# Filler matmuls on the tensor engine around the attention start and the norm boundaries of a four-layer hybrid DiT kernel

A Trainium2 kernel in raw Bass, reviewed for correctness before it was run.

## The reference

~~~python
import math
import jax, jax.numpy as jnp
from jax import lax
import numpy as np
D_MODEL = 1024
BATCH = 1
SEQ = 256
DEPTH = 4
GRID_W = 64
CTX_LEN = 256
N_MIXERS = 3
N_HEADS = 16
HEAD_DIM = D_MODEL // N_HEADS
WIN_H = 8
WIN_W = 16
CONV_W = 3
POOL_WINDOWS = (2, 4, 8, 16)
N_POOL_GROUPS = len(POOL_WINDOWS)
POOL_GC = D_MODEL // N_POOL_GROUPS
D_FF = ((8 * D_MODEL // 3 + 255) // 256) * 256
N_MOD = 6
EPS = 1e-6
N_LAYERS_A = (DEPTH + 2) // 3
N_LAYERS_B = (DEPTH + 1) // 3
N_LAYERS_C = DEPTH // 3
kernel_name = "hybrid_natten_shortconv_pool_dit"
def rms_norm(x, g):
    xf = x.astype(jnp.float32)
    y = xf * lax.rsqrt(jnp.mean(xf * xf, axis=-1, keepdims=True) + EPS)
    return (y * g.astype(jnp.float32)).astype(x.dtype)
def modulate(h, shift, scale):
    return h * (1 + scale) + shift
def swiglu(h, w1, w3, w2):
    return (jax.nn.silu(h @ w1) * (h @ w3)) @ w2
def neighbourhood_attention(hx, hc, w_qkv, w_o, rpb, need_ctx_out):
    B, N, D = hx.shape
    L = hc.shape[1]
    rows = N // GRID_W
    kh = min(WIN_H, rows)
    scale = HEAD_DIM ** -0.5
    qkv = (hx @ w_qkv).reshape(B, rows, GRID_W, 3, N_HEADS, HEAD_DIM)
    q = qkv[:, :, :, 0] * scale
    k = qkv[:, :, :, 1]
    v = qkv[:, :, :, 2]
    qkv_c = (hc @ w_qkv).reshape(B, L, 3, N_HEADS, HEAD_DIM)
    q_c = qkv_c[:, :, 0] * scale
    k_c = qkv_c[:, :, 1]
    v_c = qkv_c[:, :, 2]
    qc = np.arange(GRID_W)[:, None]
    kc = np.arange(GRID_W)[None, :]
    col_start = np.clip(qc - WIN_W // 2, 0, GRID_W - WIN_W)
    col_mask = (kc >= col_start) & (kc < col_start + WIN_W)
    dc_idx = np.clip(kc - qc, -(WIN_W - 1), WIN_W - 1) + (WIN_W - 1)
    rpb_cols = rpb.astype(jnp.float32)[:, :, dc_idx]
    def row_block(r):
        start = jnp.clip(r - kh // 2, 0, rows - kh)
        k_band = lax.dynamic_slice_in_dim(k, start, kh, axis=1)
        v_band = lax.dynamic_slice_in_dim(v, start, kh, axis=1)
        q_r = lax.dynamic_index_in_dim(q, r, axis=1, keepdims=False)
        dr_idx = start + jnp.arange(kh) - r + (WIN_H - 1)
        bias = jnp.take(rpb_cols, dr_idx, axis=1).transpose(0, 2, 1, 3)
        s_lat = jnp.einsum('bqhd,brkhd->bhqrk', q_r, k_band).astype(jnp.float32) + bias[None]
        s_lat = jnp.where(col_mask[None, None, :, None, :], s_lat, -jnp.inf)
        s_lat = s_lat.reshape(B, N_HEADS, GRID_W, kh * GRID_W)
        s_ctx = jnp.einsum('bqhd,blhd->bhql', q_r, k_c).astype(jnp.float32)
        p = jax.nn.softmax(jnp.concatenate([s_lat, s_ctx], axis=-1), axis=-1).astype(v.dtype)
        o = jnp.einsum('bhqk,bkhd->bqhd', p[..., :kh * GRID_W],
                       v_band.reshape(B, kh * GRID_W, N_HEADS, HEAD_DIM))
        o = o + jnp.einsum('bhql,blhd->bqhd', p[..., kh * GRID_W:], v_c)
        return o
    o = lax.map(row_block, jnp.arange(rows))
    yx = o.transpose(1, 0, 2, 3, 4).reshape(B, N, D) @ w_o
    yc = None
    if need_ctx_out:
        s = jnp.einsum('blhd,bmhd->bhlm', q_c, k_c).astype(jnp.float32)
        p = jax.nn.softmax(s, axis=-1).astype(v_c.dtype)
        yc = jnp.einsum('bhlm,bmhd->blhd', p, v_c).reshape(B, L, D) @ w_o
    return yx, yc
def dwconv3_centred(u, w):
    up = jnp.pad(u, ((0, 0), (1, 1), (0, 0)))
    return up[:, :-2] * w[0] + up[:, 1:-1] * w[1] + up[:, 2:] * w[2]
def short_conv_mixer(h, w_in, conv_w, w_out):
    gb, gc, val = jnp.split(h @ w_in, 3, axis=-1)
    return (gb * dwconv3_centred(gc * val, conv_w)) @ w_out
def multiscale_pool_mixer(h, w_grp, ch_scale):
    B, N, D = h.shape
    hf = h.astype(jnp.float32)
    cs = jnp.concatenate([jnp.zeros((B, 1, D), jnp.float32), jnp.cumsum(hf, axis=1)], axis=1)
    t = np.arange(N)
    outs = []
    for g, win in enumerate(POOL_WINDOWS):
        lo = np.maximum(t - win // 2, 0)
        hi = np.minimum(t + win // 2, N)
        cnt = (hi - lo).astype(np.float32)
        sl = slice(g * POOL_GC, (g + 1) * POOL_GC)
        mean = (cs[:, hi, sl] - cs[:, lo, sl]) / cnt[None, :, None]
        outs.append(mean - hf[..., sl])
    pooled = jnp.stack(outs, axis=2).astype(h.dtype)
    y = jnp.einsum('bngc,gcd->bngd', pooled, w_grp).reshape(B, N, D)
    return y * ch_scale
def setup_inputs(seed: int = 0) -> dict:
    key = jax.random.key(seed)
    ks = jax.random.split(key, 20)
    D, F = D_MODEL, D_FF
    f32 = jnp.float32
    def nrm(k, shape, s):
        return jax.random.normal(k, shape, f32) * s
    return {
        "x": nrm(ks[0], (BATCH, SEQ, D), 1.0),
        "c": nrm(ks[1], (BATCH, D), 1.0),
        "ctx": nrm(ks[2], (BATCH, CTX_LEN, D), 1.0),
        "c_ctx": nrm(ks[3], (D,), 1.0),
        "adaln_w": nrm(ks[4], (DEPTH, D, N_MOD * D), 0.5 * D ** -0.5),
        "adaln_b": nrm(ks[5], (DEPTH, N_MOD * D), 0.02),
        "norm_mix_g": 1.0 + nrm(ks[6], (DEPTH, D), 0.05),
        "norm_ffn_g": 1.0 + nrm(ks[7], (DEPTH, D), 0.05),
        "ffn_w1": nrm(ks[8], (DEPTH, D, F), D ** -0.5),
        "ffn_w3": nrm(ks[9], (DEPTH, D, F), D ** -0.5),
        "ffn_w2": nrm(ks[10], (DEPTH, F, D), F ** -0.5),
        "na_w_qkv": nrm(ks[11], (N_LAYERS_A, D, 3 * D), D ** -0.5),
        "na_w_o": nrm(ks[12], (N_LAYERS_A, D, D), D ** -0.5),
        "na_rpb": nrm(ks[13], (N_LAYERS_A, N_HEADS, 2 * WIN_H - 1, 2 * WIN_W - 1), 0.2),
        "sc_w_in": nrm(ks[14], (N_LAYERS_B, D, 3 * D), D ** -0.5),
        "sc_conv_w": nrm(ks[15], (N_LAYERS_B, CONV_W, D), CONV_W ** -0.5),
        "sc_w_out": nrm(ks[16], (N_LAYERS_B, D, D), D ** -0.5),
        "pool_w": nrm(ks[17], (N_LAYERS_C, N_POOL_GROUPS, POOL_GC, POOL_GC), POOL_GC ** -0.5),
        "pool_scale": 1.0 + nrm(ks[18], (N_LAYERS_C, D), 0.1),
        "final_g": 1.0 + nrm(ks[19], (D,), 0.05),
    }
def reference(x, c, ctx, c_ctx, adaln_w, adaln_b, norm_mix_g, norm_ffn_g, ffn_w1, ffn_w3, ffn_w2,
              na_w_qkv, na_w_o, na_rpb, sc_w_in, sc_conv_w, sc_w_out, pool_w, pool_scale, final_g):
    silu_c = jax.nn.silu(c)
    silu_cc = jax.nn.silu(c_ctx)
    for layer in range(DEPTH):
        kind = layer % N_MIXERS
        j = layer // N_MIXERS
        need_ctx_out = layer < DEPTH - 1
        mx = jnp.split((silu_c @ adaln_w[layer] + adaln_b[layer])[:, None, :], N_MOD, axis=-1)
        mc = jnp.split(silu_cc @ adaln_w[layer] + adaln_b[layer], N_MOD, axis=-1)
        hx = modulate(rms_norm(x, norm_mix_g[layer]), mx[0], mx[1])
        if kind == 0 or need_ctx_out:
            hc = modulate(rms_norm(ctx, norm_mix_g[layer]), mc[0], mc[1])
        if kind == 0:
            yx, yc = neighbourhood_attention(hx, hc, na_w_qkv[j], na_w_o[j], na_rpb[j], need_ctx_out)
        elif kind == 1:
            yx = short_conv_mixer(hx, sc_w_in[j], sc_conv_w[j], sc_w_out[j])
            yc = short_conv_mixer(hc, sc_w_in[j], sc_conv_w[j], sc_w_out[j]) if need_ctx_out else None
        else:
            yx = multiscale_pool_mixer(hx, pool_w[j], pool_scale[j])
            yc = multiscale_pool_mixer(hc, pool_w[j], pool_scale[j]) if need_ctx_out else None
        x = x + mx[2] * yx
        hx = modulate(rms_norm(x, norm_ffn_g[layer]), mx[3], mx[4])
        x = x + mx[5] * swiglu(hx, ffn_w1[layer], ffn_w3[layer], ffn_w2[layer])
        if need_ctx_out:
            ctx = ctx + mc[2] * yc
            hc = modulate(rms_norm(ctx, norm_ffn_g[layer]), mc[3], mc[4])
            ctx = ctx + mc[5] * swiglu(hc, ffn_w1[layer], ffn_w3[layer], ffn_w2[layer])
    return rms_norm(x, final_g)
_drawn_inputs = setup_inputs
def setup_inputs(seed=0):
    import zlib
    import numpy as np
    out = dict(_drawn_inputs(seed))
    spreads = {}
    factors = {'na_rpb': 8.0}
    for name, (base, spread) in spreads.items():
        noise = np.random.default_rng([zlib.crc32(name.encode()), seed]).standard_normal(out[name].shape)
        drawn = base * np.exp(spread * noise) if base else spread * noise
        out[name] = __import__('jax').numpy.asarray(drawn.astype(out[name].dtype))
    for name, factor in factors.items():
        out[name] = (out[name] * factor).astype(out[name].dtype)
    return out
~~~

## The kernel before

This version passed the check below.

Parts that the change does not touch are left out, as marked.

~~~python
from contextlib import ExitStack
from typing import NamedTuple
import numpy as np
import concourse.bass as bass
from concourse import mybir
F32 = mybir.dt.float32
F32R = mybir.dt.float32r
ALU = mybir.AluOpType
ACT = mybir.ActivationFunctionType
AXX = mybir.AxisListType.X
P = 128
EPS = 1e-6
GRID_W = 64
WIN_W = 16
CONV_W = 3
POOL_WINDOWS = (2, 4, 8, 16)
N_MOD = 6
BIG = 3.0e38
UC = 256
AC = 512
PAD = 8
class Phase(NamedTuple):
# ... lines 23 to 35 left out
def sections(ph):
    total = ph.units // 2
    cuts = sorted({0, min(ph.ada_iters, total), total - 1, total})
    for a, b in zip(cuts, cuts[1:]):
        yield a, b - a, a < ph.ada_iters, a == total - 1
def iterate(eng, first, count, body):
    if count == 1:
        body(first)
    else:
        with eng.Fori(first, first + count) as i:
            body(i)
def plan(kt, ff_tiles, depth, n_tok, n_lat):
# ... lines 48 to 59 left out
    for layer in range(depth):
# ... lines 61 to 64 left out
        if kind == 0:
            add("q", layer, wide, kt, tok, fresh=True, ada_iters=own, ada_group=4)
            add("k", layer, wide, kt, n_tok, ada_iters=own, ada_group=6)
            add("v", layer, wide, kt, n_tok, ada_iters=own, ada_group=8)
            add("wo", layer, wide, kt, tok, ada_iters=own, ada_group=10)
        elif kind == 1:
            add("conv", layer, 2 * wide, kt, tok, fresh=True)
            add("gateb", layer, wide, kt, tok, chunks=wide)
            add("scout", layer, wide, kt, tok)
# ... lines 74 to 78 left out
        per.append(nxt * (groups - sum(per)))
        add("up", layer, tiles[0], kt, tok, per[0], layer + 1, 0, tiles[0] // 2, fresh=True)
        add("down", layer, 2 * wide, tiles[0] // 2, tok, per[1], layer + 1, per[0])
        add("up", layer, tiles[1], kt, tok, per[2], layer + 1, per[0] + per[1], tiles[1] // 2,
# ... lines 83 to 85 left out
def build(nc, x, c, ctx, c_ctx, adaln_w, adaln_b, norm_mix_g, norm_ffn_g, ffn_w1, ffn_w3, ffn_w2,
          na_w_qkv, na_w_o, na_rpb, sc_w_in, sc_conv_w, sc_w_out, pool_w, pool_scale, final_g, out):
    _, SEQ, D = x.shape
    CTX = ctx.shape[1]
    DEPTH = adaln_w.shape[0]
    FF = ffn_w1.shape[2]
    HEADS, DR, DC = na_rpb.shape[1:]
    KT = D // P
    TOK = SEQ + CTX
    ROWS = SEQ // GRID_W
    HD = D // HEADS
    SCALE = float(HD) ** -0.5
    FT = FF // P
    NC = N_MOD * KT
    AG = AC // P
    assert (SEQ, CTX, HD, DEPTH, DR // 2 + 1) == (256, 256, 64, 4, 8) and ROWS <= 8 and FF % UC == 0
    phases = plan(KT, FT, DEPTH, TOK, SEQ)
    following = dict(zip(range(len(phases)), phases[1:]))
    HALF = phases[[p.name for p in phases].index("up")].units
# ... lines 105 to 111 left out
    xT = new("xT", [KT, TOK])
    hhi = new("hhi", [KT, TOK], F32R)
    hlo_at = place[0]
    hlo = new("hlo", [KT, TOK], F32R)
# ... lines 116 to 130 left out
    PW = SEQ + 2 * PAD
# ... lines 132 to 135 left out
    PG = 2 * D // AC
# ... lines 137 to 140 left out
    TR = 3
# ... lines 142 to 170 left out
    pair = [nc.alloc_psum_tensor(f"pair{p}", [P, 2, 512], F32) for p in range(2)]
    sbank = [pair[0][:, 0, :], pair[0][:, 1, :], pair[1][:, 0, :], pair[1][:, 1, :]]
    ptb = [nc.alloc_psum_tensor(f"ptb{p}", [P, 512], F32) for p in range(2)]
    adap = nc.alloc_psum_tensor("adap", [P, 512], F32)
    ssp = nc.alloc_psum_tensor("ssp", [P, 512], F32)
    obank = [adap, ssp]
    psP = [pair[p][:, :, :] for p in range(2)]
    V_B = 0
    V_GM = DEPTH * NC
    V_GF = V_GM + DEPTH * KT
    V_CW = V_GF + DEPTH * KT
    V_PS = V_CW + CONV_W * KT
    V_FG = V_PS + KT
    V_C = V_FG + KT
    V_END = V_C + 2 * KT
# ... lines 186 to 202 left out
    def sem(name):
        return nc.alloc_semaphore(name)
# ... lines 205 to 229 left out
    def norm_tokens(r):
        return SEQ if r >= 2 * DEPTH - 1 else TOK
    ATT = [layer for layer in range(DEPTH) if layer % 3 == 0]
    JOBS = {layer: (2 * SEQ // P if layer == DEPTH - 1 else 2 * TOK // P) for layer in ATT}
    JBASE = {layer: sum(KT * JOBS[m] for m in ATT if m < layer) for layer in ATT}
# ... lines 235 to 239 left out
    def finals(ph):
        return ph.name in ("wo", "scout", "pool") or (ph.name == "down" and ph.tile0 > 0)
    def norm_of(ph):
        return 2 * ph.layer + (2 if ph.name == "down" else 1)
    def pair_base(r):
# ... lines 245 to 247 left out
    def pools(r):
        return r % 2 == 0 and (r // 2) % 3 == 2 and r < 2 * DEPTH
    def cols(s):
        return slice(s * SEQ, (s + 1) * SEQ)
# ... lines 252 to 288 left out
    with nc.Block() as block:
        @block.sync
        def _(sp):
# ... lines 292 to 326 left out
            for k, ph in enumerate(phases):
                nxt = following.get(k)
                for first, count, ada, last in sections(ph):
                    def body(i):
                        for par in range(2):
# ... lines 332 to 335 left out
                            if ada:
                                load_ada(ph, i, par)
                    iterate(sp, first, count, body)
                if ph.name == "v":
                    biases(ph.layer)
# ... lines 341 to 344 left out
        @block.gpsimd
        def _(pool):
            links = [0]
            def link(ins):
                links[0] += 1
                ins.then_inc(pool_c, 1)
                pool.wait_ge(pool_c, links[0])
            link(nc.gpsimd.memset(ident[:, :], 0.0))
            nc.gpsimd.affine_select(out=ident[:, :], in_=ident[:, :], compare_op=ALU.not_equal, fill=1.0,
                                    base=0, pattern=[[-1, P]], channel_multiplier=1).then_inc(consts, 1)
            nc.gpsimd.memset(ones[:, :], 1.0).then_inc(consts, 1)
            nc.gpsimd.memset(epst[:, :], EPS).then_inc(consts, 1)
            pool.wait_ge(consts, 3)
            link(nc.gpsimd.memset(flip[:, :], 0.0))
            for p0 in range(0, P, GRID_W):
                m = flip[p0:p0 + GRID_W, :]
                ins = nc.gpsimd.affine_select(out=m, in_=m, compare_op=ALU.not_equal, fill=1.0,
                                              base=-(p0 + GRID_W - 1), pattern=[[1, P]], channel_multiplier=1)
                ins.then_inc(consts, 1)
                pool.wait_ge(consts, 4 + p0 // GRID_W)
            link(nc.gpsimd.memset(mask[:, :], 0.0))
            hw = WIN_W // 2
            for p0 in range(0, P, GRID_W):
                m = mask[p0:p0 + GRID_W, 0:GRID_W - WIN_W]
                link(nc.gpsimd.affine_select(out=m, in_=m, compare_op=ALU.is_ge, fill=-BIG,
                                             base=hw - (GRID_W - 1), pattern=[[1, GRID_W - WIN_W]],
                                             channel_multiplier=1))
                m = mask[p0:p0 + GRID_W, WIN_W:GRID_W]
                link(nc.gpsimd.affine_select(out=m, in_=m, compare_op=ALU.is_ge, fill=-BIG,
                                             base=GRID_W - 1 + hw - 1 - WIN_W,
                                             pattern=[[-1, GRID_W - WIN_W]], channel_multiplier=-1))
            for g, win in enumerate(POOL_WINDOWS):
                hw = win // 2
                for e in range(hw):
                    nc.gpsimd.memset(ratio[:, g, e:e + 1], win / (e + hw))
                for e in range(1, hw):
                    nc.gpsimd.memset(ratio[:, g, 2 * PAD - e:2 * PAD - e + 1], win / (e + hw))
            wide_mask = mask[:, :].unsqueeze(1).to_broadcast([P, 2 * ROWS, GRID_W])
            def widest_sums():
                r = [q for q in range(2 * DEPTH) if pools(q)][0]
                pool.wait_ge(hh_done, KT * (r + 1))
                pool.wait_ge(pads_ready, 1)
                window_sums(len(POOL_WINDOWS) - 1, nc.gpsimd, link).then_inc(sums_ready, 1)
            for a, layer in enumerate(ATT):
                J, B = JOBS[layer], JBASE[layer]
                def masks(j, start):
                    for par in range(2):
                        pool.wait_ge(bias_in[par], (j + (a * KT + 1)) * 16 * ROWS)
                        if not start:
                            pool.wait_ge(nm_done, j * J + (B - J + par * (J // 2) + 2))
                        elif a:
                            pool.wait_ge(nm_done, B)
                        nc.gpsimd.tensor_tensor(
                            biasm[:, par, :, :].rearrange("p q (r c) -> p (q r) c", c=GRID_W),
                            braw[:, par, :, :].rearrange("p q (r c) -> p (q r) c", c=GRID_W),
                            wide_mask, ALU.add).then_inc(bias_ready, 1)
                masks(0, True)
                with pool.Fori(1, KT) as j:
                    masks(j, False)
                if a == 0:
                    widest_sums()
        @block.tensor
        def _(pe):
            mm, tp = nc.tensor.matmul, nc.tensor.transpose
            def reduce_ada(ph, i):
                a = i * 2 + (ph.ada_unit0 + 1)
                pe.wait_ge(ada_ops, a * 8 + 8)
                for s in range(2):
                    for t in range(AG):
                        col = (i + ph.ada_group) * AG + (s * NC + t)
                        ins = mm(adap[:, bass.ds(col, 1)], acc[:, s, t * P:(t + 1) * P], ones[:, 0:1],
                                 start=True, stop=True)
                ins.then_inc(ada_reduced, 1)
            def source(ph, kt, par):
                n = slice(0, ph.tokens)
                if ph.name == "down":
                    t = par * ph.slabs + kt
                    return uhi[:, t, n], ulo[:, t, n]
                if ph.name == "scout":
                    return yhi[:, kt, n], ylo[:, kt, n]
                return hhi[:, kt, n], hlo[:, kt, n]
            def slab_wait(ph, i, par, kt):
                if ph.fresh and par == 0:
                    r = 2 * ph.layer + (1 if ph.name == "up" else 0)
                    pe.wait_ge(h_done, h_base(r) + kt + 1)
                elif ph.name == "scout" and par == 0 and kt % 2 == 0:
                    pe.wait_ge(u_done, ph.chunk0 - KT // 2 + kt // 2 + 1)
                elif ph.name == "down" and (par * ph.slabs + kt) % 2 == 0 or ph.name == "down" and kt == 0:
                    chunks = (HALF if ph.tile0 == 0 else FT - HALF) // 2
                    pe.wait_ge(u_done, ph.chunk0 - chunks + (par * ph.slabs + kt) // 2 + 1)
            def unit(ph, i, par, start, reduced=None):
                n = i * 2 + (ph.unit0 + par)
                if ph.name == "pool":
                    pe.wait_ge(u_done, ph.chunk0 + 2 * i + par + 1)
                pe.wait_ge(lo_done, n + 1)
                if not (isinstance(i, int) and n < 2):
                    pe.wait_ge(drained[par], i + ph.unit0 // 2)
                out = pair[par]
                if ph.name == "v":
                    for tt in range(ph.tokens // P):
                        t = slice(tt * P, (tt + 1) * P)
                        o = out[:, tt // 2, tt % 2 * UC:(tt % 2 + 1) * UC]
                        for kt in range(ph.slabs):
                            mm(o, hhi[:, kt, t], whi[:, par, kt, :], start=kt == 0, stop=False)
                            mm(o, hlo[:, kt, t], whi[:, par, kt, :], start=False, stop=False)
                            ins = mm(o, hhi[:, kt, t], wlo[:, par, kt, :], start=False,
                                     stop=kt == ph.slabs - 1)
                        if reduced and tt == 0:
                            reduce_ada(*reduced)
                    ins.then_inc(pe_done, 1)
                    return
                for kt in range(ph.slabs):
                    if start:
                        slab_wait(ph, i, par, kt)
                    k0 = 2 * (2 * i + par) if ph.name == "pool" else 0
                    a, b = source(ph, k0 + kt, par)
                    for m in range(2):
                        w = slice(m * P, (m + 1) * P)
                        o = out[:, m, 0:ph.tokens]
                        mm(o, whi[:, par, kt, w], a, start=kt == 0, stop=False)
                        mm(o, whi[:, par, kt, w], b, start=False, stop=False)
                        ins = mm(o, wlo[:, par, kt, w], a, start=False, stop=kt == ph.slabs - 1)
                    if reduced and kt == 1:
                        reduce_ada(*reduced)
                ins.then_inc(pe_done, 1)
            def sum_squares(r):
                n = norm_tokens(r)
                pe.wait_ge(acc_done, 7 * (r + 1))
                mm(ssp[:, 0:n], ones[:, :], acc2[:, 0, 0:n], start=True, stop=False)
                mm(ssp[:, 0:n], ones[:, :], acc2[:, 1, 0:n], start=False, stop=False)
                for m in range(2):
                    pe.wait_ge(sq_done, KT * r + KT - 1 + m)
                    ins = mm(ssp[:, 0:n], ones[:, :], sq[:, m, 0:n], start=False, stop=m == 1)
                ins.then_inc(ss_done, 1)
            def attention(layer):
                J, B = JOBS[layer], JBASE[layer]
                NJ = J * KT
                last_v = [p for p in phases if p.name == "v" and p.layer == layer][0]
                uses = (last_v.unit0 + last_v.units) // 2
                pe.wait_ge(drained[0], uses)
                pe.wait_ge(drained[1], uses)
                def scores(t):
                    p, qt = job(layer, t % J)
                    j, f = t // J, slice(HD * p, HD * (p + 1))
                    w = width(qt)
                    if t >= 4:
                        pe.wait_ge(p_done, B + t - 3)
                    mm(sbank[t % 4][:, TOK - w:TOK], qT[f, j, qt * P:(qt + 1) * P], kT[f, j, TOK - w:TOK],
                       start=True, stop=True).then_inc(s_done, 1)
                def turn(t):
                    _, qt = job(layer, t % J)
                    pe.wait_ge(p_done, B + t + 1)
                    if t >= 2:
                        pe.wait_ge(pt_done, B + t - 1)
                    for k in range(width(qt) // P):
                        ins = tp(ptb[t % 2][:, k * P:(k + 1) * P], prob[:, t % 4, k * P:(k + 1) * P],
                                 ident[:, :])
                    ins.then_inc(tr_done, 1)
                def values(t):
                    p, qt = job(layer, t % J)
                    j = t // J
                    n = width(qt) // P
                    pe.wait_ge(pt_done, B + t + 1)
                    if t >= 2:
                        pe.wait_ge(o_done, B + t - 1)
                    if j >= 1 and t % J < 2:
                        pe.wait_ge(ot_free, 2 * (KT * ATT.index(layer) + j) - 1 + t % J)
                    c0 = (2 * j + p) * HD
                    for k in range(n):
                        ins = mm(obank[t % 2][:, 0:HD], ptsb[:, t % 2, k * P:(k + 1) * P],
                                 vt[:, TOK // P - n + k, c0:c0 + HD], start=k == 0, stop=k == n - 1)
                    ins.then_inc(pv_done, 1)
                def turn_out(j):
                    pe.wait_ge(o_done, B + J * (j + 1))
                    n = J // 4
                    for half in range(2):
                        for k in range(n):
                            ins = mm(obank[half][:, k * P:(k + 1) * P], otok[:, half * n + k, :], flip[:, :],
                                     start=True, stop=True)
                        ins.then_inc(ot_done, 1)
                scores(0)
                scores(1)
                scores(2)
                for t in range(NJ + 1):
                    if t + 3 < NJ:
                        scores(t + 3)
                    if t < NJ:
                        turn(t)
                    if t % J == 1 and t > J:
                        turn_out(t // J - 1)
                    if t >= 1:
                        values(t - 1)
                turn_out(KT - 1)
            pe.wait_ge(consts, 5)
            pe.wait_ge(small_in, 16 * len(small_parts))
            for t in range(3):
                n = min(P, V_END - t * P)
                ins = tp(ptb[0][:, t * P:t * P + n], stage[0:n, t, :], ident[0:n, 0:n])
            ins.then_inc(vt_done, 1)
            def turn_x(kt):
                if kt >= 4:
                    pe.wait_ge(x_init, kt - 3)
                for tt in range(TOK // P):
                    ins = tp(sbank[kt % 4][:, tt * P:(tt + 1) * P], xtok[:, tt, kt * P:(kt + 1) * P],
                             ident[:, :])
                ins.then_inc(xtr_done, 1)
            def first_ada(g):
                pe.wait_ge(apro_in[g], 16)
                if g >= 2:
                    pe.wait_ge(arow_done, g - 1)
                for kt in range(KT):
                    ins = mm(ptb[g % 2][0:2, :], sc[:, kt, :], apro[g][:, kt, :], start=kt == 0,
                             stop=kt == KT - 1)
                ins.then_inc(apro_done, 1)
            def turn_ada(g):
                pe.wait_ge(arow_done, g + 1)
                for t in range(AG):
                    col = g * AG + t
                    ins = tp(adap[:, col:col + NC + 1:NC], arow[0:2, g % 2, t * P:(t + 1) * P], ident[0:2, 0:2])
                ins.then_inc(arow_out, 1)
            pe.wait_ge(x_in[0], 16)
            pe.wait_ge(x_in[1], 16)
            for kt in range(KT // 2):
                turn_x(kt)
            pe.wait_ge(silu_done, 1)
            first_ada(0)
            for kt in range(KT // 2, KT):
                turn_x(kt)
            first_ada(1)
            turn_ada(0)
            first_ada(2)
            turn_ada(1)
            sum_squares(0)
            first_ada(3)
            turn_ada(2)
            turn_ada(3)
            owed = None
            for ph in phases:
                if ph.name == "wo":
                    pe.wait_ge(ot_free, 2 * KT * (ATT.index(ph.layer) + 1))
                total = ph.units // 2
                cuts = sorted({0, 1, total, min(ph.ada_iters + 1, total)})
                for first, end in zip(cuts, cuts[1:]):
                    def body(i):
                        if first == 0:
                            reduced = owed
                        else:
                            reduced = (ph, i - 1) if first <= ph.ada_iters else None
                        unit(ph, i, 0, first == 0, reduced)
                        unit(ph, i, 1, first == 0)
                    iterate(pe, first, end - first, body)
                owed = (ph, total - 1) if ph.ada_iters == total else None
                if owed and ph.name in ("v", "wo"):
                    reduce_ada(*owed)
                    owed = None
                if ph.name == "v":
                    attention(ph.layer)
                if finals(ph):
                    sum_squares(norm_of(ph))
            for t in range(SEQ // P):
                for kt in range(KT):
                    if t == 0:
                        pe.wait_ge(t_done, KT * 2 * DEPTH + kt + 1)
                    ins = tp(sbank[2 * t + kt // 4][:, kt % 4 * P:(kt % 4 + 1) * P],
                             fin[:, kt, t * P:(t + 1) * P], ident[:, :])
                ins.then_inc(fin_tr, 1)
        @block.scalar
        def _(act):
            go = nc.scalar.activation
            def split_hi(ph, i, par):
                n = i * 2 + (ph.unit0 + par)
                act.wait_ge(raw_in[par], (i + (ph.unit0 // 2 + 1)) * 16)
                if not (isinstance(i, int) and n < 2):
                    act.wait_ge(pe_done, n - 1)
                go(whi[:, par, 0:ph.slabs, :], raw[:, par, 0:ph.slabs, :], ACT.Copy).then_inc(hi_done, 1)
            def square(r, i, m, n):
                if not (isinstance(i, int) and i == 0):
                    act.wait_ge(acc_done, i * 2 + (7 * r + m))
                elif r:
                    act.wait_ge(ss_done, r)
                go(sq[:, m, 0:n], xT[:, i * 2 + m, 0:n], ACT.Square).then_inc(sq_done, 1)
            def drain(ph, i, par):
                n = ph.tokens
                u = i * 2 + par
                nn = i * 2 + (ph.unit0 + par)
                src = pair[par][:, :, 0:n]
                if ph.name in ("q", "k"):
                    act.wait_ge(pe_done, nn + 1)
                    if ph.name == "k":
                        go(kT[:, bass.ds(u * 2, 2), 0:n], src, ACT.Copy).then_inc(drained[par], 1)
                        return
                    for m in range(2):
                        first = pair[par][:, m, GRID_W - 1:GRID_W]
                        turned = bass.AP(first.tensor, first.offset,
                                         [list(first.ap[0]), [GRID_W, n // GRID_W], [-1, GRID_W]])
                        ins = go(qT[:, u * 2 + m, 0:n].rearrange("p (r c) -> p r c", c=GRID_W), turned,
                                 ACT.Copy, scale=SCALE)
                    ins.then_inc(drained[par], 1)
                elif ph.name == "v":
                    act.wait_ge(pe_done, nn + 1)
                    go(vt[:, :, bass.ds(u * UC, UC)],
                       pair[par][:, :, :].rearrange("p a (b c) -> p (a b) c", c=UC), ACT.Copy)\
                        .then_inc(drained[par], 1)
                elif ph.name == "up" and par == 0:
                    act.wait_ge(pe_done, nn + 1)
                    act.wait_ge(drained[1], i + ph.unit0 // 2)
                    go(gs[:, :, 0:n], src, ACT.Silu).then_inc(drained[par], 1)
                elif ph.name == "conv" and par == 0:
                    act.wait_ge(pe_done, nn + 1)
                    act.wait_ge(drained[1], i + ph.unit0 // 2)
                    go(gs[:, :, 0:n], src, ACT.Copy).then_inc(drained[par], 1)
            def chunk_hi(dst, n, ready, count):
                act.wait_ge(ready, count)
                go(dst, tb[:, :, 0:n], ACT.Copy).then_inc(uhi_done, 1)
            def pool_hi(g):
                chunk_hi(hhi[:, 2 * g:2 * g + 2, :], TOK, tb_ready, g + 1)
            def root(r):
                n = norm_tokens(r)
                act.wait_ge(ss_done, r + 1)
                if r:
                    act.wait_ge(t_done, KT * r)
                go(rstd[:, 0:n], ssp[:, 0:n], ACT.Sqrt, bias=epst[:, 0:1], scale=1.0 / D).then_inc(sd_done, 1)
            def norm(r):
                n = norm_tokens(r)
                layer, mix = r // 2, r % 2 == 0
                if r == 2 * DEPTH:
                    return
                for kt in range(KT):
                    act.wait_ge(t_done, KT * r + kt + 1)
                    for s in range(n // SEQ):
                        bias = modv[:, layer % 2, s, (0 if mix else 3) * KT + kt:(0 if mix else 3) * KT + kt + 1]
                        if mix and layer % 3 == 2:
                            dst = hp[:, 2 * kt + s, PAD:PAD + SEQ]
                        else:
                            dst = hhi[:, kt, cols(s)]
                        ins = go(dst, tr[:, kt % TR, cols(s)], ACT.Identity, bias=bias)
                    ins.then_inc(hh_done, 1)
            def attention(layer):
                J, B = JOBS[layer], JBASE[layer]
                a = ATT.index(layer)
                def exps(j, idx, start):
                    _, qt = job(layer, idx)
                    w = width(qt)
                    t = j * J + (B + idx)
                    act.wait_ge(nm_done, t + 1)
                    if not (start and idx < 4):
                        act.wait_ge(tr_done, t - 3)
                    if not start:
                        act.wait_ge(o_done, t - J + 1)
                    go(prob[:, idx % 4, 0:w], sbank[idx % 4][:, TOK - w:TOK], ACT.Exp,
                       bias=nmx[:, idx:idx + 1], accum_out=rsum[:, idx:idx + 1]).then_inc(p_done, 1)
                def copy_turned(j, idx, start):
                    _, qt = job(layer, idx)
                    t = j * J + (B + idx)
                    act.wait_ge(tr_done, t + 1)
                    if not (start and idx < 2):
                        act.wait_ge(pv_done, t - 1)
                    go(ptsb[:, idx % 2, 0:width(qt)], ptb[idx % 2][:, 0:width(qt)], ACT.Copy)\
                        .then_inc(pt_done, 1)
                def out_hi(j):
                    n = J // 4 * P
                    for half in range(2):
                        act.wait_ge(ot_done, j * 2 + (2 * KT * a + half + 1))
                        go(hhi[:, j, half * n:(half + 1) * n], obank[half][:, 0:n], ACT.Copy)\
                            .then_inc(ot_hi, 1)
                def tile(j, start):
                    for idx in range(J):
                        exps(j, idx, start)
                        if idx:
                            copy_turned(j, idx - 1, start)
                        elif not start:
                            copy_turned(j - 1, J - 1, False)
                        if idx == 1 and not start:
                            out_hi(j - 1)
                tile(0, True)
                with act.Fori(1, KT) as j:
                    tile(j, False)
                copy_turned(KT - 1, J - 1, False)
                out_hi(KT - 1)
            for src, t, r0, n in small_parts:
                act.dma_start(stage[r0:r0 + n, t, :], src).then_inc(small_in, 16)
            act.wait_ge(vt_done, 1)
            go(vecs[:, 0:V_END], ptb[0][:, 0:V_END], ACT.Copy).then_inc(vecs_done, 1)
            act.wait_ge(vecs_done, 1)
            go(sc[:, :, :], vecs[:, V_C:V_END].rearrange("p (s k) -> p k s", s=2), ACT.Silu)\
                .then_inc(silu_done, 1)
            def copy_rows(g):
                act.wait_ge(apro_done, g + 1)
                if g >= 2:
                    act.wait_ge(arow_out, g - 1)
                go(arow[0:2, g % 2, :], ptb[g % 2][0:2, :], ACT.Copy).then_inc(arow_done, 1)
            for kt in range(KT):
                act.wait_ge(x_init, kt + 1)
# ... lines 738 to 747 left out
            for k, ph in enumerate(phases):
                nxt = following.get(k)
                for first, count, ada, last in sections(ph):
                    def body(i):
                        for par in range(2):
# ... lines 753 to 765 left out
                            if finals(ph):
# ... lines 767 to 770 left out
                                else:
                                    continue
                                r = norm_of(ph)
                                act.wait_ge(xt_done, q + pair_base(r) + 1)
                                square(r, q, 0, ph.tokens)
                                act.wait_ge(drained[par], i + (ph.unit0 // 2 + 1))
                                square(r, q, 1, ph.tokens)
                    iterate(act, first, count, body)
                if ph.name == "v":
                    attention(ph.layer)
                if finals(ph):
                    r = norm_of(ph)
                    root(r)
                    norm(r)
# ... lines 785 to 792 left out
        def _(dve):
# ... lines 794 to 853 left out
            def scales(r):
                if r == 2 * DEPTH:
                    return
                layer, mix = r // 2, r % 2 == 0
# ... lines 858 to 867 left out
            def norm(r):
# ... lines 869 to 871 left out
                def tr_free(kt):
                    if kt >= TR and pools(r):
                        dve.wait_ge(hh_done, KT * r + kt - TR + 1)
                    elif kt >= TR and r < 2 * DEPTH:
                        dve.wait_ge(h_done, h_base(r) + kt - TR + 1)
                def scaled(kt):
                    tr_free(kt)
                    for s in range(streams):
                        a = vecs[:, V_FG + kt:V_FG + kt + 1] if r == 2 * DEPTH else moda[:, s, kt:kt + 1]
                        dst = fin[:, kt, :] if r == 2 * DEPTH else tr[:, kt % TR, cols(s)]
                        ins = stt(out=dst, in0=xT[:, kt, cols(s)], scalar=a, in1=rstd[:, cols(s)],
                                  op0=ALU.mult, op1=ALU.mult)
                    ins.then_inc(t_done, 1)
                def low(kt):
# ... lines 886 to 888 left out
                    for s in range(streams):
                        c0 = (0 if mix else 3) * KT + kt
                        ins = stt(out=hlo[:, kt, cols(s)], in0=tr[:, kt % TR, cols(s)],
                                  scalar=modv[:, layer % 2, s, c0:c0 + 1],
                                  in1=hhi[:, kt, cols(s)].bitcast(F32), op0=ALU.add, op1=ALU.subtract)
                    ins.then_inc(h_done, 1)
                for kt in range(KT + 1):
                    if kt < KT:
                        scaled(kt)
                    if kt and r < 2 * DEPTH:
                        low(kt - 1)
            def pooled_tiles(ph, g):
# ... lines 901 to 914 left out
                stt(out=tb[:, :, :].rearrange("p m (s t) -> p (m s) t", s=2), in0=sums, scalar=1.0 / win,
                    in1=hp[:, 4 * g:4 * g + 4, PAD:PAD + SEQ], op0=ALU.mult, op1=ALU.subtract)\
                    .then_inc(tb_ready, 1)
                chunk_lo(ph.chunk0 + g, hhi[:, 2 * g:2 * g + 2, :], hlo[:, 2 * g:2 * g + 2, :], TOK)
            def attention(layer):
                J, B = JOBS[layer], JBASE[layer]
# ... lines 921 to 950 left out
                def out_lo(j):
                    n = J // 4 * P
                    for half in range(2):
                        dve.wait_ge(ot_hi, j * 2 + (2 * KT * a + half + 1))
                        c0 = half * n
                        tt(hlo[:, j, c0:c0 + n], obank[half][:, 0:n], hhi[:, j, c0:c0 + n].bitcast(F32),
                           ALU.subtract).then_inc(ot_free, 1)
                def tile(j, start):
                    for idx in range(J):
# ... lines 960 to 964 left out
                        elif not start:
                            normalise(j - 1, J - 3 + idx, False)
                tile(0, True)
                with dve.Fori(1, KT) as j:
                    tile(j, False)
# ... lines 970 to 973 left out
            def drain(ph, i, par):
# ... lines 975 to 1009 left out
                elif ph.name in ("wo", "scout", "pool"):
                    dve.wait_ge(pe_done, nn + 1)
                    residual(ph, i, par, i * 2 + par, True)
                elif ph.name == "down":
                    dve.wait_ge(pe_done, nn + 1)
# ... lines 1015 to 1030 left out
            for k, ph in enumerate(phases):
                nxt = following.get(k)
                if finals(ph):
                    start_squares(norm_of(ph))
                if ph.name == "down" and ph.tile0 and ph.layer < DEPTH - 1:
                    dve.wait_ge(ada_reduced, ph.ada_unit0 // 2)
                    take_mod(ph.layer + 1, 0, N_MOD)
                for first, count, with_ada, last in sections(ph):
                    def body(i):
                        for par in range(2):
# ... lines 1041 to 1057 left out
                            if finals(ph):
                                if ph.name != "down":
                                    if not (last and par == 1):
                                        add_squares(norm_of(ph), i * 2 + par, ph.tokens)
                                elif par == 1 and not last:
                                    add_squares(norm_of(ph), i, ph.tokens)
                    iterate(dve, first, count, body)
                if ph.name == "v":
                    if ph.ada_iters:
# ... lines 1067 to 1072 left out
                if finals(ph):
                    r = norm_of(ph)
                    pooled = pools(r)
                    if pooled:
# ... lines 1077 to 1088 left out
_INS = ["x", "c", "ctx", "c_ctx", "adaln_w", "adaln_b", "norm_mix_g", "norm_ffn_g", "ffn_w1", "ffn_w3",
        "ffn_w2", "na_w_qkv", "na_w_o", "na_rpb", "sc_w_in", "sc_conv_w", "sc_w_out", "pool_w",
        "pool_scale", "final_g"]
def kernel(**inputs):
# ... lines 1093 to 1098 left out
    for name in _INS:
        a = _np.ascontiguousarray(inputs[name])
        arrays[f"in_{name}_dram"] = a
        args.append(nc.dram_tensor(f"in_{name}_dram", a.shape, _mybir.dt.from_np(a.dtype), kind="ExternalInput").ap())
    shape = inputs["x"].shape
    args.append(nc.dram_tensor("out_0_dram", shape, _mybir.dt.float32, kind="ExternalOutput").ap())
# ... lines 1105 to 1108 left out
~~~

## The change

The tensor engine idles while the scalar and vector engines finish a norm, and again while the first softmax tiles of an attention layer are prepared. Idle gaps let its clock fall back to the cold rate. The change adds a helper `keep_warm(count)` that issues dummy matmuls from `hhi` into the otherwise idle PSUM bank `ptb[1]`. It is called with 6 and 8 at the start of attention and with 26 after each `sum_squares` that leads to another in-layer norm. The result is never read, so no semaphore is added.

~~~diff
--- before.py
+++ after.py
@@ -466,8 +466,11 @@
                         ins = mm(o, wlo[:, par, kt, w], a, start=False, stop=kt == ph.slabs - 1)
                     if reduced and kt == 1:
                         reduce_ada(*reduced)
                 ins.then_inc(pe_done, 1)
+            def keep_warm(count):
+                for _ in range(count):
+                    mm(ptb[1][:, :], hhi[:, 0, 0:P], hhi[:, 1, :], start=True, stop=True)
             def sum_squares(r):
                 n = norm_tokens(r)
                 pe.wait_ge(acc_done, 7 * (r + 1))
                 mm(ssp[:, 0:n], ones[:, :], acc2[:, 0, 0:n], start=True, stop=False)
@@ -480,8 +483,9 @@
                 J, B = JOBS[layer], JBASE[layer]
                 NJ = J * KT
                 last_v = [p for p in phases if p.name == "v" and p.layer == layer][0]
                 uses = (last_v.unit0 + last_v.units) // 2
+                keep_warm(6)
                 pe.wait_ge(drained[0], uses)
                 pe.wait_ge(drained[1], uses)
                 def scores(t):
                     p, qt = job(layer, t % J)
@@ -524,8 +528,9 @@
                         ins.then_inc(ot_done, 1)
                 scores(0)
                 scores(1)
                 scores(2)
+                keep_warm(8)
                 for t in range(NJ + 1):
                     if t + 3 < NJ:
                         scores(t + 3)
                     if t < NJ:
@@ -600,8 +605,10 @@
                 if ph.name == "v":
                     attention(ph.layer)
                 if finals(ph):
                     sum_squares(norm_of(ph))
+                    if norm_of(ph) < 2 * DEPTH:
+                        keep_warm(26)
             for t in range(SEQ // P):
                 for kt in range(KT):
                     if t == 0:
                         pe.wait_ge(t_done, KT * 2 * DEPTH + kt + 1)
~~~

## The check

The check is the build for the chip, then a run in the instruction-level simulator with its race detector on. The run must end, and the outputs must be finite and agree with the reference within bounds. The ways it can end:

A. it passes
B. a data race: two accesses to the same memory (SBUF, PSUM or DRAM) that nothing orders, a PSUM bank conflict among them
C. a semaphore race: a wait that different increments can meet, or an increment or clear that is not ordered with a wait and can change what the wait sees
D. deadlock or hang: instructions wait on each other for ever, whether the build finds the cycle, the simulator stops, or the run times out
E. NaN or inf turns up in an output or on the way
F. wrong values: finite, but they differ from the reference by more than the check allows
G. a read of memory that was never written or still holds another tile's data, or an access out of bounds
H. the build refuses the kernel: no space, an operand or instruction that the hardware rules do not allow, or a check of the builder such as low-precision accumulation
I. the chip stops the program with an error

## The review, before the run

The helper writes PSUM `ptb[1]` and reads SBUF `hhi[:, 0, 0:P]` and `hhi[:, 1, :]`. It carries no wait and no increment. Safety therefore depends on what the tensor queue has already waited for, and on what other engines wait for before touching those bytes.

**`ptb[1]`, safe.**
- Before attention in layer 0, its last reader is `copy_rows(3)`. The tensor engine passed that in `turn_ada(3)` through `pe.wait_ge(arow_done, g + 1)`.
- After a finished attention, `values(NJ-1)` has waited `pt_done` for the last copy.
- In attention, `turn(1)` overwrites the bank later on the same queue. ScalarE reads it only after `tr_done`, so junk never reaches `ptsb`.
- The eight banks are 4 in `pair`, 2 in `ptb`, `adap` and `ssp`. Nothing visible shares `ptb[1]`.

**Shapes and dtypes, safe.** Both operands are F32R. The stationary operand is 128x128, the moving one is `TOK` = 512 wide, and the output is 512 fp32, exactly one bank. Every call uses `start=True, stop=True`.

**Uninitialised reads, safe.** `norm(0)` filled all of `hhi` over 512 columns. In layer 3 `out_hi` rewrites only columns 0:256, but the rest keeps older written data.

**Semaphores, safe.** No count changes, so no wait target shifts and no new cycle can form.

**`keep_warm(6)` and `keep_warm(8)` against writers of `hhi`, safe.** The `q` phase waited `h_done` for every slab, so the earlier writes are ordered first. The next writer is `out_hi(0)`, behind `act.wait_ge(ot_done, ...)`. The tensor engine increments `ot_done` in `turn_out(0)`, after these matmuls on its in-order queue.

**`keep_warm(26)` against ScalarE's `norm(r)`, not safe.** This is the place that deserves the least trust. The call follows `sum_squares(norm_of(ph))`, whose last matmul does `ins.then_inc(ss_done, 1)`. That increment releases `root(r)` through `act.wait_ge(ss_done, r + 1)`. The 26 reads of `hhi` come after the increment, so `ss_done` does not cover them.

The chain then runs `root` to the vector norm to `t_done`. ScalarE `norm(r)` next does `act.wait_ge(t_done, KT * r + kt + 1)` and writes `hhi[:, kt, cols(s)]`, starting with kt = 0 and 1. Those are the two slabs the filler reads.

No hidden line can close this. After `keep_warm` the tensor engine goes to the next `unit`, and in a fresh phase it stops at `pe.wait_ge(h_done, h_base(r) + kt + 1)` before any increment. `h_done` itself depends on `norm(r)` having written `hhi`. The last tensor increment before the write is therefore always `ss_done`. No wait on ScalarE or VectorE can order the filler reads first without deadlocking.

The overlap is real in time as well. By the Trainium skill's TensorE page, 512 columns take about 213 ns warm. If each F32R matmul is one pass, 26 take at least 5.5 µs. The Sqrt over 512 columns is about 0.7 µs, and a reciprocal and the first scaled tile follow, so `hhi[:, 0]` is rewritten a few microseconds in. The filler is meant to last until `h_done`, which comes after that write.

It first happens after `wo` of layer 0. There r = 1 is not a mix norm, so `dst = hhi[:, kt, cols(s)]`. It recurs at r = 2, 3, 5, 6 and 7. At r = 4 `norm` writes `hp` instead, but `pool_hi` later writes `hhi` with no wait on the filler either.

**Numerics.** The raced data feeds only `ptb[1]`, which is overwritten before any read, so the outputs would match. A race detector that orders accesses by semaphores still reports an unordered tensor read and scalar write. Moving `ss_done` behind the filler would order it but lengthen the critical path. Reading a buffer that is constant at that point, such as `ones` or `ident`, would avoid it.

Chances: A 6, B 90, C 1, D 1, E 0.5, F 0.5, G 0.5, H 0.5, I 0.
Forecast: B.

## The result

The version failed with a data race.

~~~text
RaceCondition: Single-core race (core 0)
WRITE(hhi_50) without proper synchronization with prior op READ(hhi_50) which is PE instruction #1635, but this WRITE is only synchronized with PE instructions through #1609.
Prior Instruction I-3383 :  PE Matmult out=[dt.float32@ptb1_set:[[512, 128], [1, 512]]] in=[dt.float32r@hhi_50_set+512:[[4096, 128], [1, 512]], dt.float32r@hhi_50_set:[[4096, 128], [1, 128]]] start_tensor_calc=True stop_tensor_calc=True tile_size=(128, 128) tile_position=(0, 0) 
Current Instruction I-10057 : ACT Activation wait:S[t_done]>=9 out=[dt.float32r@hhi_50_set:[[4096, 128], [1, 256]]] in=[dt.float32@tr_79_set:[[1536, 128], [1, 256]], dt.float32@modv_94_set+24:[[192, 128], [1, 1]], 1, 0] func=ActivationFunctionType.Identity 
~~~

## The repair

A later version passed the same check. Against the failing version:

~~~diff
--- before.py
+++ after.py
@@ -463,19 +463,19 @@
                         o = out[:, m, 0:ph.tokens]
                         mm(o, whi[:, par, kt, w], a, start=kt == 0, stop=False)
                         mm(o, whi[:, par, kt, w], b, start=False, stop=False)
                         ins = mm(o, wlo[:, par, kt, w], a, start=False, stop=kt == ph.slabs - 1)
                     if reduced and kt == 1:
                         reduce_ada(*reduced)
                 ins.then_inc(pe_done, 1)
             def keep_warm(count):
                 for _ in range(count):
-                    mm(ptb[1][:, :], hhi[:, 0, 0:P], hhi[:, 1, :], start=True, stop=True)
+                    mm(ptb[1][:, 0:P], ident[:, :], ident[:, :], start=True, stop=True)
             def sum_squares(r):
                 n = norm_tokens(r)
                 pe.wait_ge(acc_done, 7 * (r + 1))
                 mm(ssp[:, 0:n], ones[:, :], acc2[:, 0, 0:n], start=True, stop=False)
                 mm(ssp[:, 0:n], ones[:, :], acc2[:, 1, 0:n], start=False, stop=False)
                 for m in range(2):
                     pe.wait_ge(sq_done, KT * r + KT - 1 + m)
                     ins = mm(ssp[:, 0:n], ones[:, :], sq[:, m, 0:n], start=False, stop=m == 1)
                 ins.then_inc(ss_done, 1)
~~~

## Why

The fault is the operands of the filler `mm(ptb[1][:, :], hhi[:, 0, 0:P], hhi[:, 1, :], start=True, stop=True)`, combined with the call `keep_warm(26)` placed after `sum_squares(norm_of(ph))`. The last matmul of `sum_squares` does `ins.then_inc(ss_done, 1)`. That increment lets ScalarE and VectorE run the norm that overwrites `hhi`. The 26 fillers come after it on the tensor queue, read `hhi`, and increment nothing.

The message decodes exactly.
- ScalarE's write waits for `t_done>=9`. With KT = 1024 / 128 = 8, `KT * r + kt + 1` equals 9 at r = 1, kt = 0, the norm after `wo` of layer 0.
- Its bias is `modv_94_set+24`, which is column `3 * KT + kt` = 24 of layer 0, stream 0. It writes 256 columns from the start of `hhi`, which is `hhi[:, 0, cols(0)]`.
- The prior read has its moving operand at offset 512, which is `hhi[:, 1, :]` since TOK = 512. Its stationary operand is 128 columns at offset 0. The stationary operand overlaps the write in columns 0 to 127.
- The write is ordered after tensor instructions through #1609, and the offending read is #1635. The difference is 26, the argument of the call. So #1609 fits the `ss_done` matmul, and #1610 to #1635 are the fillers.

The order of events is as follows. Matmul #1609 raises `ss_done`, and `root(1)` passes `act.wait_ge(ss_done, r + 1)`. VectorE scales tile 0 and raises `t_done` to 9. ScalarE then writes slab 0. Nothing in that chain follows a filler.

No later tensor increment can help. The next fresh unit stops at `pe.wait_ge(h_done, h_base(r) + kt + 1)` before it increments anything, and `h_done` comes after this write. Before the change, every tensor read of the old contents of `hhi` lay ahead of the `ss_done` increment on the in-order queue, so the same wait covered all of them.

The repair changes one line. The filler now reads `ident[:, :]` for both operands, so no filler touches `hhi`. In the lines printed, `ident` is written only by the two GpSimd instructions at the start, and the tensor engine passes `pe.wait_ge(consts, 5)` before its first matmul. This cures the race, because no later writer is left to order against. The output narrows to `ptb[1][:, 0:P]` because `ident` is 128 columns wide. Narrowing alone would not have cured it, since the stationary read of slab 0 would remain. The call sites and the counts 6, 8 and 26 are unchanged.

The evidence does not settle whether the narrower fillers still keep the clock up, nor whether any output of the failing version would have been wrong. Only this one report is shown, so the same overlap at r = 2, 3, 5, 6 and 7, and at `pool_hi`, is read from the code and was not seen in a report.

## On a chip

Probably no harm to the outputs: in the code shown, the filler's result lands in `ptb[1]`, and every visible reader of that bank that comes after a filler first waits for a later tensor write to it. The Trainium skill's page "Trainium Architecture — The Big Picture" calls unsynchronised access to the same memory a real hazard, but here the race could only corrupt values that are thrown away. This rests on the code, and no chip run is shown.

## The review in hindsight

The review was right. The deciding step was to place the filler relative to the increment rather than to the earlier waits: "The 26 reads of `hhi` come after the increment, so `ss_done` does not cover them." The tool's pair #1609 and #1635 is that sentence in numbers.

The second useful step was to show that no line left out could add an order. The tensor engine's next increment lies behind `h_done`, which lies behind the write. That settled the matter without reading the omitted parts.

The review also named the first occurrence, after `wo` of layer 0 at r = 1, and suggested `ident` as a source, which is what the repair uses.

The paragraph on microseconds was not needed. The message speaks only of missing synchronisation, and the ordering argument was already complete.

## What to carry to other kernels

When work without a semaphore is added after an instruction that carries an increment, list what that increment releases. Every operand of the new work needs the check, its reads included, even when its result is thrown away. A semaphore on an earlier matmul says nothing about later matmuls on the same queue. For the inputs of filler work, look first for buffers that are written once, already waited for on that engine, and not written again; the output bank still needs its own check against every reader and writer.
